# A change to a kernel

A Trainium2 kernel in Tile. Each change is traced through the code before it is run; then its result is given, and at the end why.

## The inputs

From the reference program:

~~~python
D_MODEL = 1024
BATCH = 1
SEQ = 256
DEPTH = 2
D_MIX = D_MODEL
D_RG = D_MIX // 2
RG_BLOCKS = 8
RG_BLOCK_W = D_RG // RG_BLOCKS
CONV_W = 4
RG_C = 8.0
GLA_HEADS = 4
GLA_VD = D_MIX - D_RG
GLA_KD = GLA_VD // 2
GLA_DK = GLA_KD // GLA_HEADS
GLA_DV = GLA_VD // GLA_HEADS
GLA_RANK = 16
GLA_TAU = 16.0
GLA_CHUNK = 64
D_IN = 2 * D_RG + 2 * GLA_KD + 2 * GLA_VD + GLA_RANK
D_FF = 2816
N_EXPERTS = 8
TOP_K = 2
N_DENSE = (DEPTH + 1) // 2
N_MOE = DEPTH // 2
EPS = 1e-6
DEPTH_2 = 1
GRID_W = 64
CTX_LEN = 256
HEAD_DIM = 64
A_HEADS = 4
R_HEADS = 4
R_DK = 64
R_DV = 128
A_QK = A_HEADS * 2 * HEAD_DIM
A_V = A_HEADS * 2 * HEAD_DIM
R_QK = R_HEADS * R_DK
R_V = R_HEADS * R_DV
D_IN_2 = 2 * A_QK + A_V + 2 * R_QK + 2 * R_V
D_MIX_2 = A_V + R_V
Q_BLOCK = 128
RET_CHUNK = 128
ROPE_BASE = 10000.0
N_EXPERTS_2 = 64
N_GROUPS = 8
TOPK_GROUPS = 4
TOP_K_2 = 8
D_EXPERT = D_MODEL // 4
D_SHARED = D_MODEL // 4
ROUTED_SCALE = 2.5
MOE_BLOCK = 128
NORM_EPS = 1e-6
_drawn_inputs = setup_inputs
def setup_inputs(seed=0):
    out = dict(first_inputs(seed))
    for name, value in second_inputs(seed + 1).items():
        if name != "x":
            out[name + "_2"] = value
    return out
def setup_inputs(seed=0):
    import zlib
    import numpy as np
    out = dict(_drawn_inputs(seed))
    spreads = {}
    factors = {'rg_ba': 31.975,
     'rg_bx': 6.36,
     'lambda_q2_2': 3.128,
     'lambda_k2_2': 8.0,
     'dattn_norm_g_2': 3.303,
     'ret_norm_g_2': 3.69}
    for name, (base, spread) in spreads.items():
        noise = np.random.default_rng([zlib.crc32(name.encode()), seed]).standard_normal(out[name].shape)
        drawn = base * np.exp(spread * noise) if base else spread * noise
        out[name] = __import__('jax').numpy.asarray(drawn.astype(out[name].dtype))
    for name, factor in factors.items():
        out[name] = (out[name] * factor).astype(out[name].dtype)
    return out
~~~

## The kernel

This version passes the check below. Parts that the changes do not touch are left out, as marked.

~~~python
import numpy as np
from contextlib import ExitStack
import concourse.bass as bass
import concourse.tile as tile
from concourse import mybir
F32 = mybir.dt.float32
F32R = mybir.dt.float32r
I32 = mybir.dt.int32
U32 = mybir.dt.uint32
AF = mybir.ActivationFunctionType
OP = mybir.AluOpType
AX = mybir.AxisListType
PSUM = bass.MemoryType.PSUM
EPS = 1e-6
BIG = 1.0e6
NBIG = 1.0e30
N1 = 8
N2 = 64
NU = 11
NSTAT = 2
# ... lines 21 to 28 stand in the diff
EARLY = (2, 2, 2)
PAR = {}
def _cols():
    o = 0
    for name, n in (("c", 8), ("c2", 8), ("cc", 8), ("g1", 8), ("g2", 8), ("mix0", 8), ("ffn0", 8),
                    ("mix1", 8), ("ffn1", 8), ("cw0", 16), ("cw1", 16), ("cb0", 4), ("cb1", 4),
                    ("rb0", 8), ("rb1", 8), ("lam", 8), ("ret", 4), ("retb", 8), ("bg0", 2), ("bg1", 2),
                    ("gn0", 1), ("gn1", 1), ("dg", 1), ("rg", 1), ("rbias", 64)):
# ... lines 37 to 41 left out
def _ccols():
    o = 0
    for name, n in (("id", 128), ("tri", 128), ("ones", 128), ("iota", 128), ("causal", 64), ("lt8", 64),
                    ("sel", 384), ("pm", 4), ("cap", 64)):
# ... lines 46 to 71 left out
def _consts2():
# ... lines 73 to 76 left out
    parts = [np.maximum(rel, 0.0), np.maximum(-rel, 0.0), (rel >= 0) * 0.125, (rel <= 0) * 0.125, qi]
    return np.concatenate(parts, 1).astype(np.float32)
def _rope():
# ... lines 80 to 87 left out
    cc = np.stack([c, c], 2).reshape(256, 64)
    ss = np.stack([-s, s], 2).reshape(256, 64)
# ... lines 90 to 105 left out
def layout(I):
    I = {k: np.asarray(v) for k, v in I.items()}
    A = {}
    A["x"] = I["x"].reshape(256, 1024)
    A["xc"] = I["ctx_2"].reshape(256, 1024)
    def ada(w):
        return w.reshape(8, 128, 3, 2048).transpose(2, 0, 1, 3).reshape(24, 128, 2048)
# ... lines 113 to 185 left out
class Ring:
    def __init__(self, k):
        self.k, self.order, self.at = k, [], 0
        self.ready, self.raw, self.gran, self.half, self.hold = [], [], [], None, False
        self.busy = 0
    def add(self, srcs, split=True):
        self.order += [(s, split) for s in srcs]
    def load(self):
        src, split = self.order[self.at]
# ... lines 195 to 200 left out
    def ahead(self, n):
        while len(self.ready) + len(self.raw) + (self.half is not None) < n and self.at < len(self.order):
            self.load()
    def pull(self, eng=None):
# ... lines 205 to 210 left out
        w, split = self.ready.pop(0)
# ... lines 212 to 220 left out
        for _, split in self.ready + self.order[self.at:self.at + 4]:
# ... lines 222 to 225 left out
    def early(self, n, raws, eng=None, hold=None):
        hold = self.hold if hold is None else hold
# ... lines 228 to 251 left out
class K:
    def __init__(self, ctx, tc, I, out, dbg=None, stop=None):
        self.ctx, self.tc, self.nc, self.I, self.out = ctx, tc, tc.nc, I, out
        self.dbg, self.stop = dbg or {}, stop
        nc = tc.nc
        self.V, self.S, self.G, self.T = nc.vector, nc.scalar, nc.gpsimd, nc.tensor
        ctx.enter_context(tc.manual_schedule())
        self.sb = ctx.enter_context(tc.tile_pool(name="sb", bufs=1))
        self.fillers = []
        self.prep = []
    def pool(self, name, space=None):
        kw = dict(space=space) if space is not None else {}
        return self.tc.tile_pool(name=name, bufs=1, reuse_waits="tile", **kw)
# ... lines 265 to 267 left out
    def c(self, name):
        lo, hi = CST[name]
        return self.cst[:, lo:hi]
# ... lines 271 to 273 left out
    def split(self, w, eng=None):
# ... lines 275 to 277 left out
        (eng or self.V).tensor_tensor(out=lo, in0=w, in1=hi.bitcast(F32), op=OP.subtract)
# ... lines 279 to 286 left out
    def fill(self, n=1):
        other = 1 if n < 99 else 99
        while self.fillers and (n > 0 and self.ring.can_get() if self.fillers[0][0] else other > 0):
            weights, f = self.fillers.pop(0)
            f()
            n -= weights
            other -= not weights
    def setup(self, pp):
        nc, sb, V, S = self.nc, self.sb, self.V, self.S
        I = self.I
# ... lines 297 to 317 left out
        self.ones = self.c("ones")
# ... lines 319 to 323 left out
        V.tensor_scalar(out=nv, in0=v, scalar1=-1.0, scalar2=None, op0=OP.mult)
        V.tensor_tensor(out=al, in0=v, in1=nv, op=OP.max)
        S.activation(out=e, in_=al, func=AF.Exp, scale=-1.0)
        V.tensor_scalar(out=a, in0=e, scalar1=2.0, scalar2=None, op0=OP.add)
        V.reciprocal(out=s, in_=a)
        V.tensor_tensor(out=s, in0=s, in1=e, op=OP.mult)
        V.tensor_tensor(out=s2, in0=s, in1=s, op=OP.mult)
        V.tensor_scalar(out=a, in0=s2, scalar1=1.0 / 17, scalar2=1.0 / 15, op0=OP.mult, op1=OP.add)
# ... lines 332 to 334 left out
        V.tensor_tensor(out=a, in0=a, in1=s, op=OP.mult)
        V.tensor_scalar(out=m, in0=nv, scalar1=0.0, scalar2=None, op0=OP.max)
        self.sp = sb.tile([128, n], F32, name="sp")
        V.scalar_tensor_tensor(out=self.sp, in0=a, scalar=2.0, in1=m, op0=OP.mult, op1=OP.add)
        self.sp2 = sb.tile([128, 8], F32, name="sp2")
        V.tensor_scalar(out=self.sp2, in0=self.sp[:, :8], scalar1=2.0, scalar2=None, op0=OP.mult)
        self.nsp4 = sb.tile([128, 8], F32, name="nsp4")
        V.tensor_scalar(out=self.nsp4, in0=self.sp[:, :8], scalar1=-4.0, scalar2=None, op0=OP.mult)
        self.lg = sb.tile([128, 12], F32, name="lg")
        V.tensor_scalar(out=self.lg, in0=self.sp[:, 8:20], scalar1=-1.0, scalar2=None, op0=OP.mult)
        self.rbh = sb.tile([128, 16], F32, name="rbh")
        lo = PAR["rb0"][0]
        V.tensor_scalar(out=self.rbh, in0=self.par[:, lo:lo + 16], scalar1=0.5, scalar2=None, op0=OP.mult)
        self.gnh = sb.tile([128, 4], F32, name="gnh")
        lo = PAR["gn0"][0]
        V.tensor_scalar(out=self.gnh[:, 0:2], in0=self.par[:, lo:lo + 2], scalar1=0.5, scalar2=None, op0=OP.mult)
        V.tensor_scalar(out=self.gnh[:, 2:3], in0=self.p("dg"), scalar1=0.8, scalar2=None, op0=OP.mult)
        V.tensor_scalar(out=self.gnh[:, 3:4], in0=self.p("rg"), scalar1=0.5, scalar2=None, op0=OP.mult)
        pr = pp.tile([128, 2, 64], F32, name="lpr")
        V.tensor_tensor(out=pr, in0=lq[:, 0:2], in1=lq[:, 2:4], op=OP.mult)
        l2 = pp.tile([128, 2], F32, name="l2")
        V.reduce_sum(out=l2, in_=pr, axis=AX.X)
        S.activation(out=l2, in_=l2, func=AF.Exp)
        self.nlam = sb.tile([128, 1], F32, name="nlam")
        V.tensor_tensor(out=self.nlam, in0=l2[:, 1:2], in1=l2[:, 0:1], op=OP.subtract)
        lam_init = 0.8 - 0.6 * float(np.exp(-0.3 * 0))
        V.tensor_scalar(out=self.nlam, in0=self.nlam, scalar1=-lam_init, scalar2=None, op0=OP.add)
    def ada_start(self, l):
        sb = self.sb
# ... lines 364 to 369 left out
        T = self.T
# ... lines 371 to 384 left out
    def ada_cols(self, st, b, al):
        T, V, sb = self.T, self.V, self.sb
# ... lines 387 to 394 left out
        if b == 0:
# ... lines 396 to 399 left out
            if st["modc"] is not None:
                st["Ac"] = sb.tile([128, 8], F32, name="Ac")
                V.scalar_tensor_tensor(out=st["Ac"], in0=st["modc"][:, 8:16], scalar=1.0, in1=self.p(nm), op0=OP.add, op1=OP.mult)
# ... lines 403 to 416 left out
    def ada_jobs(self, st, bs, ps, tag=("a", 1), tag2=("t", 1)):
        def al(shape, tag=tag):
            return ps.tile(shape, F32, name="ada", tag=tag[0], bufs=tag[1])
        def al2(shape):
            return al(shape, tag2)
        jobs, rest = [], []
# ... lines 423 to 435 left out
    def msq(self):
        return self.sb.tile([128, 8], F32, name="msq", tag="msq", bufs=4)
    def norm(self, x, xn, ss=None, junk=None):
        V, S = self.V, self.S
        v = self.msq()
        if ss is None:
            ss = self.msq()
            sq = xn if junk is None else junk
            S.activation(out=sq[:, 0], in_=x[:, 0], func=AF.Square, scale=1.0 / 32, accum_out=ss[:, 0:1])
            V.scalar_tensor_tensor(out=sq[:, 1], in0=x[:, 1], scalar=1.0 / 1024, in1=x[:, 1], op0=OP.mult, op1=OP.mult, accum_out=ss[:, 1:2])
            V.tensor_scalar(out=v[:, 0:2], in0=ss[:, 0:2], scalar1=EPS, scalar2=None, op0=OP.add)
        else:
            V.scalar_tensor_tensor(out=v[:, 0:2], in0=ss[:, 0:4:2], scalar=EPS, in1=ss[:, 1:4:2], op0=OP.add, op1=OP.add)
        r = self.rms(v[:, 0:2], 2)
        self.ring.early(1, 0)
        self.scaled(x, xn, r)
    def scaled(self, x, xn, r):
        V, S = self.V, self.S
        S.activation(out=xn[:, 0, 0:512], in_=x[:, 0, 0:512], func=AF.Copy, scale=r[:, 0:1])
        V.tensor_scalar(out=xn[:, 1], in0=x[:, 1], scalar1=r[:, 1:2], scalar2=None, op0=OP.mult)
        S.activation(out=xn[:, 0, 512:1024], in_=x[:, 0, 512:1024], func=AF.Copy, scale=r[:, 0:1])
    def act_tiles(self):
        hi = self.sb.tile([128, 8, 256], F32R, name="acth", tag="acth", bufs=2)
        lo = self.sb.tile([128, 8, 256], F32R, name="actl", tag="actl", bufs=2)
        return hi, lo
    def put(self, ps, A, B, hi, lo, on_act):
        V, S = self.V, self.S
# ... lines 463 to 471 left out
    def flip_xn(self, xn, ps, tags, dp):
        tag, bufs = tags[dp]
        b = ps.tile([128, 2, 256], F32, name="tps", tag=tag, bufs=bufs)
        for t in range(2):
            for k in range(2):
                d = 2 * dp + k
                self.T.transpose(b[:, k, 128 * t:128 * t + 128], xn[:, t, 128 * d:128 * d + 128], self.ident)
        return b
    def to_T(self, xn, A, B, ps, tags, banks=None):
        hi, lo = self.act_tiles()
        V, S = self.V, self.S
# ... lines 483 to 494 left out
        def parts(dp):
            c = slice(2 * dp, 2 * dp + 2)
            S.copy(hi[:, c], tt[dp])
            V.tensor_tensor(out=lo[:, c], in0=tt[dp], in1=hi[:, c].bitcast(F32), op=OP.subtract)
# ... lines 499 to 509 left out
    def proj_T(self, h, ps, w2s=None, after=()):
# ... lines 511 to 524 left out
        for half in range(2):
# ... lines 526 to 532 left out
    def proj_tok256(self, h, ps, w2s, after=()):
# ... lines 534 to 546 left out
    def w_out(self, cat, y, gate, half, ss=None, after=()):
        for cc in range(2):
# ... lines 549 to 572 left out
    def add_gated(self, y, gate, t, cc, ss=None):
        V = self.V
        s = self.sb.tile([128, 512], F32, name="gty", tag="gty", bufs=1)
        V.tensor_tensor(out=s, in0=y, in1=gate[:, 512 * cc:512 * cc + 512], op=OP.mult)
        xs = self.x[:, t, 512 * cc:512 * cc + 512]
        V.tensor_tensor(out=xs, in0=xs, in1=s, op=OP.add)
        if ss is not None:
            self.S.activation(out=y, in_=xs, func=AF.Square, scale=1.0 / 32, accum_out=ss[:, 2 * t + cc:2 * t + cc + 1])
    def mixer(self, l, st, h, jobs):
        nc, V, S, T, sb, I = self.nc, self.V, self.S, self.T, self.sb, self.I
        flat = "p a b -> p (a b)"
        with self.pool("mx") as mp, self.pool("mxp", PSUM) as ps:
# ... lines 585 to 603 left out
            fl = mp.tile([128, 128], F32R, name="fl")
# ... lines 605 to 622 left out
            for ct in range(4):
                S.activation(out=u[:, ct], in_=up[:, ct, 0:256], func=AF.Identity,
                             scale=cw[:, ct:ct + 1], bias=cb[:, ct:ct + 1])
# ... lines 626 to 686 left out
            for kk in range(2):
                for ct in range(4):
                    S.activation(out=th[kk][:, ct], in_=gb[2 * kk + ct // 2][:, ct % 2], func=AF.Tanh, scale=0.5,
                                 bias=self.rbh[:, 8 * l + 4 * kk + ct:8 * l + 4 * kk + ct + 1])
# ... lines 691 to 706 left out
            for ct in range(4):
                S.activation(out=a[:, ct], in_=th[0][:, ct], func=AF.Exp, scale=self.nsp4[:, 4 * l + ct:4 * l + ct + 1],
                             bias=self.nsp4[:, 4 * l + ct:4 * l + ct + 1])
            for ct in range(4):
                S.activation(out=th[0][:, ct], in_=th[0][:, ct], func=AF.Tanh, scale=self.sp2[:, 4 * l + ct:4 * l + ct + 1],
                             bias=self.sp2[:, 4 * l + ct:4 * l + ct + 1])
# ... lines 713 to 783 left out
            half = [[a[:, 4 * i:4 * i + 4] for a in cat] for i in range(2)]
            self.w_out(half[0], y, st["gm"], 0)
            self.heads_T(ps, sg, self.gnh[:, l:l + 1], half[1], "t", 1)
            ss = self.msq()
# ... lines 788 to 792 left out
        return ss
    def head_norm(self, sq, po, sg, mult=True):
        V = self.V
        ss = self.sb.tile([128, 8], F32, name="hss", tag="hss", bufs=1)
        V.reduce_sum(out=ss, in_=sq.rearrange("p t (a b) -> p (t a) b", a=4), axis=AX.X)
        v = self.msq()
        V.tensor_scalar(out=v, in0=ss, scalar1=1.0 / 128, scalar2=EPS, op0=OP.mult, op1=OP.add)
# ... lines 800 to 803 left out
        for t in range(2):
            src = sg[:, t] if mult else po[t]
            V.tensor_tensor(out=sg[:, t].rearrange("p (a b) -> p a b", a=4), in0=src.rearrange("p (a b) -> p a b", a=4),
                            in1=r[:, 4 * t:4 * t + 4].unsqueeze(2).broadcast_to([128, 4, 128]), op=OP.mult)
    def heads_T(self, ps, src, gain, cat, tag, bufs):
        V, S, T = self.V, self.S, self.T
        for j in range(2):
            b = ps.tile([128, 2, 256], F32, name="hT", tag=tag, bufs=bufs)
            for i in range(2):
                for t in range(2):
                    c = 2 * j + i
                    T.transpose(b[:, i, 128 * t:128 * t + 128], src[:, t, 128 * c:128 * c + 128], self.ident)
            hi, lo = cat[0][:, 2 * j:2 * j + 2], cat[1][:, 2 * j:2 * j + 2]
            S.activation(out=hi, in_=b, func=AF.Copy, scale=gain)
# ... lines 818 to 824 stand in the diff
        def second(u, G):
            b = ps.tile([128, 2, 2, 128], F32, name="gT", tag="t", bufs=tbufs)
            for f in range(2):
                for t in range(2):
                    T.transpose(b[:, f, t], G[t][:, 128 * f:128 * f + 128], self.ident)
            gh = pool.tile([128, 2, 256], F32R, name="gh", tag="gh", bufs=min(2, nu))
            gl = pool.tile([128, 2, 256], F32R, name="glo", tag="glo", bufs=min(2, nu))
            bf = b.rearrange("p f t k -> p f (t k)")
            S.copy(gh, bf)
            V.tensor_tensor(out=gl, in0=bf, in1=gh.bitcast(F32), op=OP.subtract)
            def mul(t, cc, f, w2):
                self.mm3(y[t][cc], (gh[:, f, 128 * t:128 * t + 128], gl[:, f, 128 * t:128 * t + 128]),
                         (w2[0][:, 512 * cc:512 * cc + 512], w2[1][:, 512 * cc:512 * cc + 512]),
                         u == 0 and f == 0, u == nu - 1 and f == 1)
# ... lines 839 to 844 left out
            return mul if u == nu - 1 else go
        for u in range(nu):
            hb = [ps.tile([128, 512], F32, name="fh", tag="h", bufs=2) for _ in range(2)]
            go = None
            for half in range(2):
                for g in range(2):
                    w2 = self.granule()
                    for k in range(2):
                        d = 4 * half + 2 * g + k
# ... lines 854 to 863 stand in the diff
                S.activation(out=s, in_=hb[t][:, 0:256], func=AF.Silu)
                gt = pool.tile([128, 256], F32, name="G", tag="G", bufs=2 * min(2, nu))
                V.tensor_tensor(out=gt, in0=s, in1=hb[t][:, 256:512], op=OP.mult)
                G.append(gt)
            if go is not None:
                go()
            pend = (u, G)
            self.fill(nfill)
        yield
        mul = second(*pend)
        self.ring.hold = True
        ws = self.ring.granules(2)
        for t in range(2):
            for cc in range(2):
# ... lines 878 to 880 left out
                finish(t, cc, y[t][cc])
        self.ring.hold = False
    def gather_jobs(self, mp, ps, blocks, moe):
        V, S, T = self.V, self.S, self.T
        xnh, xnl, A, B, pos, gate = [moe[k] for k in ("xnh", "xnl", "A", "B", "pos", "gate")]
        nb = len(blocks)
        light = [len(blk) > 1 for blk in blocks]
        R = {}
# ... lines 889 to 894 left out
                        V.tensor_scalar(out=P[:, t, o:o + n], in0=self.c("iota")[:, :n], scalar1=pos[:, t, col:col + 1],
                                        scalar2=None, op0=OP.is_equal)
# ... lines 897 to 899 left out
        def turned():
# ... lines 901 to 908 left out
            gp = ps.tile([128, 2], F32, name="gp", tag="t", bufs=2)
# ... lines 910 to 919 left out
        def place():
            def tile(shape, dt, tag):
                return self.sb.tile(shape, dt, name="xe", tag=tag, bufs=2)
            c = [slice(128 * j, 128 * j + 128) for j in range(nb)]
            if all(light):
                a = tile([128, 8, 256], F32, "acth")
                R["x"], R["at"] = [a[:, :, c[j]] for j in range(nb)], [(a, None, slice(0, 128 * nb), slice(0, 128 * nb))]
            elif not any(light):
                hi, lo = self.act_tiles()
                R["x"], R["at"] = [(hi[:, :, c[j]], lo[:, :, c[j]]) for j in range(nb)], [(hi, lo, slice(0, 128 * nb), slice(0, 128 * nb))]
            else:
                a, w = tile([128, 8, 128], F32, "actl"), tile([128, 2, 8, 128], F32R, "acth")
                R["x"] = [a if light[j] else (w[:, 0], w[:, 1]) for j in range(nb)]
                R["at"] = [(a, None, slice(0, 128), c[j]) if light[j] else (w[:, 0], w[:, 1], slice(0, 128), c[j]) for j in range(nb)]
        def part(d):
# ... lines 935 to 937 left out
            for t in range(2):
                for xx in (xnh, xnl):
                    T.matmul(b, xx[:, t, 128 * d:128 * d + 128], R["P"][:, t, :n], start=i == 0, stop=i == 3,
                             skip_group_check=True)
                    i += 1
            last = R.pop("last", None)
            for hi, lo, to, c in R["at"]:
                if lo is not None:
                    R["last"] = self.put(b[:, c], A[:, d:d + 1], B[:, d:d + 1], hi[:, d, to], lo[:, d, to], True)
                elif nb == len(R["at"]) or d % 2 == 0:
                    V.tensor_scalar(out=hi[:, d, to], in0=b[:, c], scalar1=A[:, d:d + 1], scalar2=B[:, d:d + 1], op0=OP.mult, op1=OP.add)
                else:
                    S.activation(out=hi[:, d, to], in_=b[:, c], func=AF.Identity, bias=B[:, d:d + 1], scale=A[:, d:d + 1])
            if last is not None:
                last()
# ... lines 953 to 959 stand in the diff
        pend = None
        def slot():
            if urgent:
                urgent.pop(0)()
            elif prep:
                prep.pop(0)()
        def second(st):
            G, u, y = st["G"], st["u"], st["y"]
            def flip():
# ... lines 969 to 971 left out
                if st["light"]:
                    st["g"] = mp.tile([128, 2, 128], F32, name="ghf", tag="gh", bufs=2)
                    S.copy(st["g"], b)
                else:
                    gh = mp.tile([128, 2, 128], F32R, name="gh", tag="gh", bufs=2)
                    gl = mp.tile([128, 2, 128], F32R, name="glo", tag="glo", bufs=2)
                    S.copy(gh, b)
                    V.tensor_tensor(out=gl, in0=b, in1=gh.bitcast(F32), op=OP.subtract)
# ... lines 980 to 999 left out
        def scatter(st, last=False):
            y, PT, j = st["y"], st["R"]["PT"], st["j"]
# ... lines 1002 to 1004 left out
            for cc in range(2):
                c = slice(512 * cc, 512 * cc + 512)
                yg.append(self.sb.tile([128, 2, 256], F32, name="yg", tag="putt", bufs=3).rearrange("p a b -> p (a b)"))
                V.tensor_tensor(out=yg[cc], in0=y[cc], in1=moe["gf"][:, c], op=OP.mult)
                S.copy(yh[:, c], yg[cc])
            for cc in range(2):
                c = slice(512 * cc, 512 * cc + 512)
                V.tensor_tensor(out=yl[:, c], in0=yg[cc], in1=yh[:, c].bitcast(F32), op=OP.subtract)
            def job(cc, t):
                c = slice(512 * cc, 512 * cc + 512)
# ... lines 1015 to 1018 left out
                if last:
                    tail(t, cc, b)
            return [lambda cc=cc, t=t: job(cc, t) for cc in range(2) for t in range(2)]
        for gi, blocks in enumerate(groups):
            nxt = None
            while prep:
# ... lines 1025 to 1030 stand in the diff
                light = len(blk) > 1
                x = R["x"][j]
                y = [ps.tile([128, 512], F32, name="ey", tag="y", bufs=4) for _ in range(2)]
                for u in range(nu):
                    hb = ps.tile([128, 512], F32, name="eh", tag="h", bufs=2)
                    go = None
# ... lines 1037 to 1039 left out
                    for half in range(2):
                        if light:
                            w = [self.ring.get(), self.ring.get()]
                        for k in range(4):
                            d = 4 * half + k
# ... lines 1045 to 1054 left out
                            if nu == 1 and go is not None and light and not pend["light"] and d in HALF2:
# ... lines 1056 to 1060 left out
                    if nu == 1 and go is not None and not pend["light"]:
# ... lines 1062 to 1065 left out
                    V.scalar_tensor_tensor(out=G, in0=hb[:, 256:512], scalar=R["gs"][:, j:j + 1], in1=si, op0=OP.mult, op1=OP.mult)
                    if go is not None:
                        go()
                        if nu == 1:
                            self.ring.early(2, 0)
                        if pend["u"] == nu - 1:
                            urgent += scatter(pend)
                    pend = dict(G=G, u=u, y=y, light=light, R=R, j=j)
            R = nxt
        while urgent:
            urgent.pop(0)()
        flip, go = second(pend)
        flip()
        while prep:
            prep.pop(0)()
        go()
        for f in scatter(pend, True):
            f()
    def dense_fallback(self, n, src, gtab, moe, ps):
        tc, nc, V, S, T = self.tc, self.nc, self.V, self.S, self.T
# ... lines 1086 to 1092 stand in the diff
                    d = 2 * dp + k
                    for t in range(2):
                        o = b[:, k, 128 * t:128 * t + 128]
                        mm(o, xnh[:, t, 128 * d:128 * d + 128].bitcast(F32), self.ident, start=True, stop=False, skip_group_check=True)
                        mm(o, xnl[:, t, 128 * d:128 * d + 128].bitcast(F32), self.ident, start=False, stop=True, skip_group_check=True)
                    S.activation(out=h[:, d], in_=b[:, k], func=AF.Identity, bias=B[:, d:d + 1], scale=A[:, d:d + 1])
            ga = fp.tile([128, 2, 1], F32, name="ga")
            sh = fp.tile([128, 2, n], F32, name="gsh")
            w = fp.tile([128, 2048], F32, name="wfb")
            si = fp.tile([128, 256], F32, name="sfb")
            G = fp.tile([128, 2, 256], F32, name="Gfb")
            gT = fp.tile([128, 2, 128], F32, name="gTfb")
            with tc.For_i(0, n) as i:
                def load(k):
                    nc.sync.dma_start(w, src[bass.ds(i, 1), k].rearrange("o p n -> p (o n)"))
                V.tensor_copy(ga, gtab[:, :, 0:1])
                V.tensor_copy(sh[:, :, :n - 1], gtab[:, :, 1:])
                V.tensor_copy(gtab[:, :, :n - 1], sh[:, :, :n - 1])
                hb = [ps.tile([128, 512], F32, name="fbh", tag="h", bufs=2) for _ in range(2)]
                for half in range(2):
                    load(half)
                    for t in range(2):
                        for k in range(4):
                            d = 4 * half + k
# ... lines 1117 to 1131 left out
    def xn_parts(self, xn, xnh, xnl, t):
        self.S.copy(xnh[:, t], xn[:, t])
        self.V.tensor_tensor(out=xnl[:, t], in0=xn[:, t], in1=xnh[:, t].bitcast(F32), op=OP.subtract)
# ... lines 1135 to 1138 left out
        S, V, w = self.S, self.V, self.rw
# ... lines 1140 to 1142 left out
        V.tensor_tensor(out=wl, in0=w, in1=wh.bitcast(F32), op=OP.subtract)
        return wh, wl
    def router(self, rp, ps, wh, wl, n, h):
        S, V, T = self.S, self.V, self.T
        b = ps.tile([128, 512], F32, name="lgT", tag="t", bufs=2)
        for d in range(8):
            for i, (a, k) in enumerate(((wh, 0), (wh, 1), (wl, 0))):
# ... lines 1150 to 1152 left out
        S.copy(lT, b[:n, :256])
# ... lines 1154 to 1157 left out
    def rank8(self, rp, v):
        V = self.V
        s = [128, 2, 8, 8]
        o, e = v.unsqueeze(2).broadcast_to(s), v.unsqueeze(3).broadcast_to(s)
        gt = rp.tile(s, F32, name="rgt", tag="rgt", bufs=1)
        eq = rp.tile(s, F32, name="req", tag="req", bufs=1)
        V.tensor_tensor(out=gt, in0=o, in1=e, op=OP.is_gt)
        V.tensor_tensor(out=eq, in0=o, in1=e, op=OP.is_equal)
        lt = self.c("lt8").rearrange("p (a b) -> p a b", a=8)
        for t in range(2):
            V.tensor_tensor(out=eq[:, t], in0=eq[:, t], in1=lt, op=OP.mult)
        V.tensor_tensor(out=gt, in0=gt, in1=eq, op=OP.add)
        r = rp.tile([128, 2, 8], F32, name="rank8", tag="rank8", bufs=1)
        V.reduce_sum(out=r, in_=gt, axis=AX.X)
        return r
# ... lines 1173 to 1179 stand in the diff
            xnl = mp.tile([128, 2, 1024], F32R, name="xnl")
            gate = mp.tile([128, 2, 8], F32, name="gate")
            ov = mp.tile([128, 2, 8], F32, name="ov")
            pos = mp.tile([128, 2, 8], F32, name="pos")
# ... lines 1184 to 1201 stand in the diff
                b = ps.tile([128, 2, 8], F32, name="posp", tag="t", bufs=2)
                tri, ones = self.c("tri"), self.ones
# ... lines 1204 to 1209 stand in the diff
                    S.activation(out=gate[:, t], in_=lg[:, t], func=AF.Exp, bias=nm[:, t:t + 1])
                V.tensor_tensor(out=gate, in0=gate, in1=sel, op=OP.mult)
                s = rp.tile([128, 2], F32, name="gsum")
# ... lines 1213 to 1269 stand in the diff
        mm = T.matmul
        with self.pool("m2") as mp, self.pool("m2p", PSUM) as ps:
            self.fillers += jobs(ps)
            def bank(shape, tag):
                return ps.tile(shape, F32, name="ps_" + tag, tag=tag, bufs=dict(h=2, t=1, s=2, y=2, a=1)[tag])
# ... lines 1275 to 1278 left out
            def proj(hh, w2s, f1=None, f2=None):
                b = bank([128, 2, 256], "h")
                def then(f):
# ... lines 1282 to 1285 left out
                    self.fill(1)
# ... lines 1287 to 1289 left out
            self.ring.hold = True
# ... lines 1291 to 1300 left out
            xn = mp.tile([128, 2, 1024], F32, name="xn2", tag="rv")
# ... lines 1302 to 1341 left out
            ex = mp.tile([128, 8, 128], F32, name="ex", tag="pp")
# ... lines 1343 to 1362 left out
            units = [(hd, t) for hd in range(4) for t in range(2)]
# ... lines 1364 to 1477 left out
            def gate(j):
# ... lines 1479 to 1513 left out
            ss = self.msq()
# ... lines 1515 to 1517 left out
    def moe2(self, st, ss):
        nc, tc, V, S, T, I, sb = self.nc, self.tc, self.V, self.S, self.T, self.I, self.sb
        A, B, gf = st["A2"], st["B2"], st["gf"]
        with self.pool("me") as mp, self.pool("mep", PSUM) as ps, self.pool("eg") as gp:
            xnh = mp.tile([128, 2, 1024], F32R, name="xnh")
            xnl = mp.tile([128, 2, 1024], F32R, name="xnl")
            gate = mp.tile([128, 2, 64], F32, name="gate")
            pos = mp.tile([128, 2, 64], F32, name="pos")
            perm = mp.tile([64, 64], F32, name="perm")
            order = mp.tile([1, 64], I32, name="order")
            flag = mp.tile([1, 1], I32, name="flag")
            ident = self.ident
            with self.pool("sh") as sp, self.pool("rt") as rp:
                xn = self.sb.tile([128, 2, 1024], F32, name="xn", tag="acth", bufs=2)
# ... lines 1532 to 1542 left out
                sel = rp.tile(s3, F32, name="sel")
# ... lines 1544 to 1551 left out
                gm = rp.tile([128, 2, 8], F32, name="gm_")
# ... lines 1553 to 1581 left out
                V.reduce_sum(out=s, in_=sc, axis=AX.X)
# ... lines 1583 to 1587 left out
                dg = rp.tile([64, 64], F32, name="dgk")
# ... lines 1589 to 1591 left out
                key = rp.tile([64, 1], F32, name="key")
                def slots():
                    b = ps.tile([128, 512], F32, name="cntp", tag="t", bufs=2)
                    for t in range(2):
                        T.matmul(b[:64, 0:1], mk[:, t], self.ones[:, 0:1], start=t == 0, stop=t == 1, skip_group_check=True)
                    V.tensor_copy(cnt, b[:64, 0:1])
                    V.scalar_tensor_tensor(out=key, in0=cnt, scalar=64.0, in1=pm[:, 3:4], op0=OP.mult, op1=OP.add)
                    V.scalar_tensor_tensor(out=key, in0=pm[:, 2:3], scalar=BIG, in1=key, op0=OP.mult, op1=OP.add)
                    V.tensor_scalar(out=dg, in0=ident[:64, :64], scalar1=key, scalar2=None, op0=OP.mult)
                    b = ps.tile([128, 512], F32, name="posT", tag="t", bufs=2)
# ... lines 1602 to 1616 stand in the diff
                S.copy(gT, b[:64, 0:256])
                b = ps.tile([128, 512], F32, name="ordp", tag="t", bufs=2)
                T.matmul(b[0:1, 0:64], pm[:, 0:1], perm, start=True, stop=True, skip_group_check=True)
                T.matmul(b[0:1, 64:128], cnt, perm, start=True, stop=True, skip_group_check=True)
                V.tensor_copy(order, b[0:1, 0:64])
                fl = rp.tile([1, 64], F32, name="fl")
                V.tensor_tensor(out=fl, in0=b[0:1, 64:128], in1=self.c("cap")[0:1], op=OP.is_gt)
                self.xn_parts(xn, xnh, xnl, 1)
# ... lines 1625 to 1627 left out
                for i, a in enumerate((posT, gT)):
                    for t in range(2):
                        T.matmul(b[:, i, t], a[:, 128 * t:128 * t + 128], perm, start=True, stop=True, skip_group_check=True)
                V.tensor_scalar(out=pos, in0=b[:, 1], scalar1=0.0, scalar2=BIG, op0=OP.is_equal, op1=OP.mult)
                V.tensor_tensor(out=pos, in0=pos, in1=b[:, 0], op=OP.add)
                V.tensor_copy(gate, b[:, 1])
                groups = self.groups2()
                moe = dict(xnh=xnh, xnl=xnl, A=A, B=B, pos=pos, gate=gate, gf=gf)
                jobs, R = self.gather_jobs(gp, ps, groups[0], moe)
                jobs.pop(0)()
                f1 = rp.tile([1, 1], F32, name="f1")
                V.reduce_sum(out=f1, in_=fl, axis=AX.X)
                V.tensor_copy(flag, f1)
# ... lines 1641 to 1649 left out
            fl = nc.values_load(flag[0:1, 0:1], min_val=0, max_val=64)
            with tc.If(fl > 0):
                with self.pool("fg") as fp:
                    gtab = fp.tile([128, 2, N2], F32, name="gtab")
# ... lines 1654 to 1667 left out
            with self.pool("ex") as ep:
                fg = self.sb.tile([128, 1024], F32, name="fg", tag="gm", bufs=1)
                nc.gpsimd.dma_start(fg, I["fg"][1])
                sx = self.msq()
                def tail(t, cc, b):
                    xs, i = self.x[:, t, 512 * cc:512 * cc + 512], 2 * t + cc
                    S.activation(out=b, in_=xs, func=AF.Square, scale=1.0 / 32, accum_out=sx[:, i:i + 1])
                    V.tensor_tensor(out=xs, in0=xs, in1=fg[:, 512 * cc:512 * cc + 512], op=OP.mult)
# ... lines 1676 to 1695 left out
    def units(self, src, n, between=None):
        for u in range(n + 1):
            if u < n:
                self.ring.add(src(u)[0:2])
            if u > 0:
                self.ring.add(src(u - 1)[2:3])
            if between is not None and u < n:
                between(u)
    def moe2_tiles(self, fixed):
        I, nc = self.I, self.nc
        regs = {}
        def tile_of(k, i):
            def f():
                if k < NSTAT:
                    return I["we"][k, i]
                if k not in regs:
                    regs[k] = nc.sync.value_load(self.order[0:1, k:k + 1], min_val=0, max_val=N2 - 1)
                return I["we"][bass.ds(regs[k], 1), i].rearrange("o p n -> p (o n)")
# ... lines 1714 to 1726 left out
    def run(self):
        I = self.I
        self.ring = ring = Ring(self)
        with self.pool("sp") as pp:
            self.setup(pp)
        wd, wada, wm = I["wd"], I["wada"], I["wm"]
        def dense(o, n):
            ring.add([wd[o + i] for i in range(n)])
        def ada(l, b):
            return [wada[24 * l + 8 * b + d] for d in range(8)]
# ... lines 1737 to 1741 left out
        ring.add(ada(0, 0), split=False)
        extra = ada(0, 1) + ada(0, 2)
# ... lines 1744 to 1746 left out
        with self.pool("a0", PSUM) as ps, self.pool("n0") as np_:
            xn = np_.tile([128, 2, 1024], F32, name="xn")
            self.norm(self.x, xn)
            jobs = self.ada_jobs(st0, (0,), ps, ("a", 1), ("a", 1))
# ... lines 1751 to 1755 left out
            h = self.to_T(xn, st0["A1"], st0["B1"], ps, None, banks)
        ss = self.mixer(0, st0, h, lambda ps: self.ada_jobs(st0, (1, 2), ps))
# ... lines 1758 to 1761 left out
        extra = ada(1, 0)
        self.units(lambda u: [wd[FFN + 3 * u + i] for i in range(3)], NU,
                   lambda u: (ring.add(extra[:1], split=False), extra[:1] and extra.pop(0)))
        extra = ada(1, 1) + ada(1, 2)
        mixed(WIN[1], extra, PER)
        mixed(WOUT[1], extra, PERO)
        with self.pool("f0") as fp, self.pool("f0p", PSUM) as ps:
            with self.pool("n1") as np_:
                xn = np_.tile([128, 2, 1024], F32, name="xn")
                self.norm(self.x, xn, ss)
                h = self.to_T(xn, st0["A2"], st0["B2"], ps, [("y", 4)] * 4)
            self.fillers += self.ada_jobs(st1, (0,), ps)
            gf = st0["gf"]
            ss = self.msq()
            for _ in self.ffn(h, NU, ps, lambda t, cc, y: self.add_gated(y, gf, t, cc, ss), fp, 1, 1):
                pass
            self.dump("xf0", self.x)
            with self.pool("n2") as np_:
# ... lines 1780 to 1787 stand in the diff
            return
        extra = ada(2, 1) + ada(2, 2)
        mixed(WIN2, extra, (2, 2, 2, 2, 1, 1, 1, 1, 1, 1, 1, 1))
        dense(WOUT2, 4)
        st2 = self.ada_start(2)
        with self.pool("hc") as hp:
            hcf = hp.tile([128, 8, 256], F32, name="hcf")
            hc, sx, su = self.moe1(st1, st2, ss, hcf)
        self.units(lambda u: [wd[SHARED + i] for i in range(3)], 1)
        self.moe2_tiles(True)
        ss = self.mixer2(st2, lambda ps: self.ada_jobs(st2, (1, 2), ps), hc, sx, su)
        if self.stop == "xm2":
            return
        self.moe2(st2, ss)
    def dump_h(self, name, h):
        if name in self.dbg:
            t = self.sb.tile([128, 2048], F32, name="dmp", tag="ring", bufs=RING)
# ... lines 1805 to 1810 left out
    arrays, I = {}, {}
# ... lines 1812 to 1814 left out
        I[name] = nc.dram_tensor(f"in_{name}_dram", a.shape, mybir.dt.from_np(a.dtype), kind="ExternalInput").ap()
# ... lines 1816 to 1821 left out
~~~

## The check

Each version is built for the chip and then run in the instruction-level simulator with its race detector on. The run must end, and the outputs must be finite and agree with the reference within bounds. A version can fail by a data race, a semaphore race, a deadlock, NaN or inf, wrong values, a read of memory that it has not written, or a refusal by the build. The simulator fills memory that was never written with NaN and refuses most reads of bytes that still belong to an earlier tile. Tile gives a tile its slot at its first write; tiles of one tag take their slots in the order in which the code first writes them, while other ready work may be reordered; a deadlock over slots is found when the kernel is built. The race detector takes semaphore waits and drains, with what follows from them, as order. Queue order serves between TensorE's matmuls and transposes, except in the row-tile case below; on another engine it does not order a compute instruction's write after an earlier compute instruction's read, whatever the distance. It also counts as data races, when nothing orders them, two engines on one PSUM bank and 32-partition quadrant, reads included; two matmuls from different row tiles of one tiling mode into one bank and quadrant; and two Pool instructions in which different Q7 cores both read or both write the same 16 partitions, the cores being counted from each operand's start partition. A wait on an engine's compute instruction covers its earlier compute instructions. Most reads of SBUF or PSUM bytes last written under another tensor's name are refused, padding included.

## Change 1, to the kernel above

~~~diff
--- before.py
+++ after.py
@@ -21,8 +21,9 @@
 NHEAVY = 8
 RING = 7
 NSPLIT = 4
-MID = 2
+MID = (5, 6)
 EARLY2 = (3, 5)
+FILL1 = (3, 3)
 HALF2 = (5, 6)
 AHEAD = 5
 PER, PERO = (1, 1, 1, 2, 2, 2, 2, 2, 2, 1), (0, 0, 0, 0)
@@ -818,7 +819,7 @@
             f = "p a b -> p (a b)"
             V.scalar_tensor_tensor(out=lo.rearrange(f), in0=b.rearrange(f), scalar=gain,
                                    in1=hi.bitcast(F32).rearrange(f), op0=OP.mult, op1=OP.subtract)
-    def ffn(self, h, nu, ps, finish, pool, nfill, tbufs, mid=()):
+    def ffn(self, h, nu, ps, finish, pool, nfill, tbufs, mid={}):
         V, S, T = self.V, self.S, self.T
         y = [[ps.tile([128, 512], F32, name="fy", tag="y", bufs=4) for _ in range(2)] for _ in range(2)]
         pend = None
@@ -854,10 +855,10 @@
                         for t in range(2):
                             self.mm3(hb[t], (h[0][:, d, 128 * t:128 * t + 128], h[1][:, d, 128 * t:128 * t + 128]),
                                      (w2[0][:, 512 * k:512 * k + 512], w2[1][:, 512 * k:512 * k + 512]), d == 0, d == 7)
+                        if d in mid:
+                            mid[d]()
                     if half == 0 and g == 1 and pend is not None:
                         go = second(*pend)
-                    for f in mid[2 * half + g:2 * half + g + 1]:
-                        f()
             G = []
             for t in range(2):
                 s = pool.tile([128, 256], F32, name="si", tag="si", bufs=2)
@@ -953,7 +954,7 @@
             if d == 7 and "last" in R:
                 R.pop("last")()
         return [first] + [lambda d=d: part(d) for d in range(8)] + [turned], R
-    def experts(self, groups, nu, moe, gp, mp, ps, R, extra, tail):
+    def experts(self, groups, nu, moe, gp, mp, ps, R, extra, tail, lead=()):
         V, S, T = self.V, self.S, self.T
         mm = T.matmul
         urgent, prep = [], []
@@ -1025,6 +1026,8 @@
                 prep.pop(0)()
             if gi + 1 < len(groups):
                 prep, nxt = self.gather_jobs(gp, ps, groups[gi + 1], moe)
+                if gi == 0:
+                    prep = list(lead) + prep
             else:
                 prep = extra
             for j, blk in enumerate(blocks):
@@ -1086,7 +1089,7 @@
         xnh, xnl, A, B, gf = [moe[k] for k in ("xnh", "xnl", "A", "B", "gf")]
         mm = T.matmul
         with self.pool("fb") as fp:
-            h = self.sb.tile([128, 8, 256], F32, name="hfb", tag="acth", bufs=2)
+            h = self.sb.tile([128, 8, 256], F32, name="hfb", tag="actl", bufs=2)
             for dp in range(4):
                 b = ps.tile([128, 2, 256], F32, name="fbt", tag="t", bufs=2)
                 for k in range(2):
@@ -1173,7 +1176,7 @@
     def moe1(self, st, st2, ss, hcf):
         nc, tc, V, S, T, I = self.nc, self.tc, self.V, self.S, self.T, self.I
         A, B = st["A2"], st["B2"]
-        with self.pool("me") as mp, self.pool("mep", PSUM) as ps:
+        with self.pool("me") as mp, self.pool("mep", PSUM) as ps, self.pool("eg") as gp:
             self.ring.hold = True
             self.fillers += self.ada_jobs(st2, (0,), ps, ("y", 4), ("y", 4))
             xnh = mp.tile([128, 2, 1024], F32R, name="xnh")
@@ -1184,18 +1187,17 @@
             flag = mp.tile([1, 1], I32, name="flag")
             with self.pool("rt") as rp:
                 xn = rp.tile([128, 2, 1024], F32, name="xn")
+                self.norm(self.x, xn, ss)
                 wh, wl = self.router_parts(rp, 8)
-                self.norm(self.x, xn, ss)
-                self.fill(3)
+                self.fill(FILL1[0])
                 h = self.to_T(xn, A, B, ps, [("y", 4)] * 4)
-                xc = rp.tile([128, 2, 1024], F32, name="xc")
+                xc = self.sb.tile([128, 2, 1024], F32, name="xc", tag="acth", bufs=2)
                 nc.gpsimd.dma_start(xc, I["xc"].rearrange("(t p) d -> p t d", p=128))
                 lgp = self.router(rp, ps, wh, wl, 8, h)
-                for t in range(2):
-                    self.xn_parts(xn, xnh, xnl, t)
+                self.xn_parts(xn, xnh, xnl, 0)
                 lg = rp.tile([128, 2, 8], F32, name="lg")
                 S.copy(lg, lgp)
-                self.fill(3)
+                self.fill(FILL1[1])
                 rank = self.rank8(rp, lg)
                 sel = rp.tile([128, 2, 8], F32, name="sel")
                 V.tensor_scalar(out=sel, in0=rank, scalar1=2.0, scalar2=None, op0=OP.is_lt)
@@ -1204,6 +1206,18 @@
                 T.matmul(b[:, 0], tri, sel[:, 0], start=True, stop=True, skip_group_check=True)
                 T.matmul(b[:, 1], ones, sel[:, 0], start=True, stop=False, skip_group_check=True)
                 T.matmul(b[:, 1], tri, sel[:, 1], start=False, stop=True, skip_group_check=True)
+                out_ = rp.tile([128, 2, 8], F32, name="unsel")
+                V.tensor_scalar(out=out_, in0=sel, scalar1=-BIG, scalar2=BIG, op0=OP.mult, op1=OP.add)
+                V.tensor_tensor(out=pos, in0=b, in1=out_, op=OP.add)
+                groups = [[((2 * g, 128),), ((2 * g + 1, 128),)] for g in range(N1 // 2)]
+                moe = dict(xnh=xnh, xnl=xnl, A=A, B=B, pos=pos, gate=gate, gf=st["gf"])
+                jobs, R = self.gather_jobs(gp, ps, groups[0], moe)
+                jobs.pop(0)()
+                self.xn_parts(xn, xnh, xnl, 1)
+                V.tensor_scalar(out=ov, in0=b, scalar1=128.0, scalar2=None, op0=OP.is_ge)
+                V.tensor_tensor(out=ov, in0=ov, in1=sel, op=OP.mult)
+                on = rp.tile([128, 1], F32, name="on")
+                V.reduce_sum(out=on, in_=ov.rearrange("p a b -> p (a b)"), axis=AX.X)
                 nm = rp.tile([128, 2], F32, name="nm")
                 V.tensor_reduce(out=nm, in_=lg, axis=AX.X, op=OP.max, negate=True)
                 for t in range(2):
@@ -1213,57 +1227,49 @@
                 V.reduce_sum(out=s, in_=gate, axis=AX.X)
                 V.reciprocal(out=s, in_=s)
                 V.tensor_tensor(out=gate, in0=gate, in1=s.unsqueeze(2).broadcast_to([128, 2, 8]), op=OP.mult)
-                V.tensor_scalar(out=sel, in0=sel, scalar1=-BIG, scalar2=BIG, op0=OP.mult, op1=OP.add)
-                V.tensor_tensor(out=pos, in0=b, in1=sel, op=OP.add)
-                V.tensor_scalar(out=ov, in0=b, scalar1=128.0, scalar2=None, op0=OP.is_ge)
-                V.tensor_scalar(out=sel, in0=sel, scalar1=0.0, scalar2=None, op0=OP.is_equal)
-                V.tensor_tensor(out=ov, in0=ov, in1=sel, op=OP.mult)
-                on = rp.tile([128, 1], F32, name="on")
-                V.reduce_sum(out=on, in_=ov.rearrange("p a b -> p (a b)"), axis=AX.X)
+                for i, f in enumerate(jobs):
+                    f()
+                    if i == 2:
+                        fb = ps.tile([128, 512], F32, name="flp", tag="t", bufs=2)
+                        T.matmul(fb[0:1, 0:1], on, ones[:, 0:1], start=True, stop=True)
+                        V.tensor_copy(flag, fb[0:1, 0:1])
+                    self.fill(1)
                 self.fill(99)
-                fb = ps.tile([128, 512], F32, name="flp", tag="t", bufs=2)
-                T.matmul(fb[0:1, 0:1], on, ones[:, 0:1], start=True, stop=True)
-                V.tensor_copy(flag, fb[0:1, 0:1])
                 self.norm(xc, xc, junk=hcf.rearrange("p (t d) n -> p t (d n)", t=2))
-                for dp in range(4):
-                    b = self.flip_xn(xc, ps, [("y", 4)] * 4, dp)
-                    for k in range(2):
-                        d = 2 * dp + k
-                        S.activation(out=hcf[:, d], in_=b[:, k], func=AF.Identity, bias=st2["Bc"][:, d:d + 1], scale=st2["Ac"][:, d:d + 1])
-            groups = [[((2 * g, 128),), ((2 * g + 1, 128),)] for g in range(N1 // 2)]
-            moe = dict(xnh=xnh, xnl=xnl, A=A, B=B, pos=pos, gate=gate, gf=st["gf"])
-            with self.pool("eg") as gp:
-                jobs, R = self.gather_jobs(gp, ps, groups[0], moe)
-                for f in jobs:
-                    f()
-                self.ring.hold = False
-                self.ring.ahead(RING)
-                fl = nc.values_load(flag[0:1, 0:1], min_val=0, max_val=2048)
-                with tc.If(fl > 0):
-                    with self.pool("fg") as fp:
-                        gtab = fp.tile([128, 2, N1 * NU], F32, name="gtab")
-                        V.tensor_tensor(out=ov, in0=ov, in1=gate, op=OP.mult)
-                        for t in range(2):
-                            V.tensor_copy(gtab[:, t].rearrange("p (a b) -> p a b", b=NU),
-                                          ov[:, t].unsqueeze(2).broadcast_to([128, N1, NU]))
-                        self.dense_fallback(N1 * NU, I["wm"], gtab, moe, ps)
-                with self.pool("ex") as ep:
-                    fg = self.sb.tile([128, 1024], F32, name="fg", tag="gm", bufs=1)
-                    nc.gpsimd.dma_start(fg, I["fg"][0])
-                    out = {}
-                    def parts(k):
-                        if k == 0:
-                            out["hc"] = self.act_tiles()
-                        c = slice(4 * k, 4 * k + 4)
-                        S.copy(out["hc"][0][:, c], hcf[:, c])
-                        V.tensor_tensor(out=out["hc"][1][:, c], in0=hcf[:, c], in1=out["hc"][0][:, c].bitcast(F32), op=OP.subtract)
-                    sx, su = self.msq(), self.msq()
-                    def tail(t, cc, b):
-                        xs, i = self.x[:, t, 512 * cc:512 * cc + 512], 2 * t + cc
-                        S.activation(out=b, in_=xs, func=AF.Square, scale=1.0 / 32, accum_out=sx[:, i:i + 1])
-                        V.tensor_tensor(out=xs, in0=xs, in1=fg[:, 512 * cc:512 * cc + 512], op=OP.mult)
-                        S.activation(out=b, in_=xs, func=AF.Square, scale=1.0 / 32, accum_out=su[:, i:i + 1])
-                    self.experts(groups, NU, moe, gp, ep, ps, R, [lambda k=k: parts(k) for k in range(2)], tail)
+            def context(dp):
+                b = self.flip_xn(xc, ps, [("t", 2)] * 4, dp)
+                for k in range(2):
+                    d = 2 * dp + k
+                    S.activation(out=hcf[:, d], in_=b[:, k], func=AF.Identity, bias=st2["Bc"][:, d:d + 1], scale=st2["Ac"][:, d:d + 1])
+            lead = [lambda dp=dp: context(dp) for dp in range(4)]
+            self.ring.hold = False
+            self.ring.ahead(RING)
+            fl = nc.values_load(flag[0:1, 0:1], min_val=0, max_val=2048)
+            with tc.If(fl > 0):
+                with self.pool("fg") as fp:
+                    gtab = fp.tile([128, 2, N1 * NU], F32, name="gtab")
+                    V.tensor_tensor(out=ov, in0=ov, in1=gate, op=OP.mult)
+                    for t in range(2):
+                        V.tensor_copy(gtab[:, t].rearrange("p (a b) -> p a b", b=NU),
+                                      ov[:, t].unsqueeze(2).broadcast_to([128, N1, NU]))
+                    self.dense_fallback(N1 * NU, I["wm"], gtab, moe, ps)
+            with self.pool("ex") as ep:
+                fg = self.sb.tile([128, 1024], F32, name="fg", tag="gm", bufs=1)
+                nc.gpsimd.dma_start(fg, I["fg"][0])
+                out = {}
+                def parts(k):
+                    if k == 0:
+                        out["hc"] = self.act_tiles()
+                    c = slice(4 * k, 4 * k + 4)
+                    S.copy(out["hc"][0][:, c], hcf[:, c])
+                    V.tensor_tensor(out=out["hc"][1][:, c], in0=hcf[:, c], in1=out["hc"][0][:, c].bitcast(F32), op=OP.subtract)
+                sx, su = self.msq(), self.msq()
+                def tail(t, cc, b):
+                    xs, i = self.x[:, t, 512 * cc:512 * cc + 512], 2 * t + cc
+                    S.activation(out=b, in_=xs, func=AF.Square, scale=1.0 / 32, accum_out=sx[:, i:i + 1])
+                    V.tensor_tensor(out=xs, in0=xs, in1=fg[:, 512 * cc:512 * cc + 512], op=OP.mult)
+                    S.activation(out=b, in_=xs, func=AF.Square, scale=1.0 / 32, accum_out=su[:, i:i + 1])
+                self.experts(groups, NU, moe, gp, ep, ps, R, [lambda k=k: parts(k) for k in range(2)], tail, lead)
         return out["hc"], sx, su
     def mixer2(self, st, jobs, hc, sx, su):
         nc, V, S, T, sb, I = self.nc, self.V, self.S, self.T, self.sb, self.I
@@ -1602,15 +1608,16 @@
                     T.matmul(b[:64, 0:256], mk[:, 0], tri2, start=True, stop=False, skip_group_check=True)
                     T.matmul(b[:64, 128:256], mk[:, 1], tri2[:, 0:128], start=False, stop=True, skip_group_check=True)
                     S.copy(posT, b[:64, 0:256])
+                def ranks():
+                    b = ps.tile([128, 512], F32, name="keyr", tag="t", bufs=2)
+                    T.matmul(b[:64, 0:64], self.ones[:64, :64], dg, start=True, stop=True)
+                    V.tensor_scalar(out=dg, in0=b[:64, 0:64], scalar1=key, scalar2=None, op0=OP.is_gt)
+                    rk = rp.tile([64, 1], F32, name="rk")
+                    V.reduce_sum(out=rk, in_=dg, axis=AX.X)
+                    V.tensor_scalar(out=perm, in0=self.c("iota")[:64, :64], scalar1=rk, scalar2=None, op0=OP.is_equal)
+                sh = self.ffn(h, 1, ps, lambda t, cc, y: self.add_gated(y, gf, t, cc), sp, 0, 2, {MID[0]: slots, MID[1]: ranks})
+                next(sh)
                 self.xn_parts(xn, xnh, xnl, 0)
-                sh = self.ffn(h, 1, ps, lambda t, cc, y: self.add_gated(y, gf, t, cc), sp, 0, 2, MID * [lambda: None] + [slots])
-                next(sh)
-                b = ps.tile([128, 512], F32, name="keyr", tag="t", bufs=2)
-                T.matmul(b[:64, 0:64], self.ones[:64, :64], dg, start=True, stop=True)
-                V.tensor_scalar(out=dg, in0=b[:64, 0:64], scalar1=key, scalar2=None, op0=OP.is_gt)
-                rk = rp.tile([64, 1], F32, name="rk")
-                V.reduce_sum(out=rk, in_=dg, axis=AX.X)
-                V.tensor_scalar(out=perm, in0=self.c("iota")[:64, :64], scalar1=rk, scalar2=None, op0=OP.is_equal)
                 b = ps.tile([128, 512], F32, name="gtp", tag="t", bufs=2)
                 for t in range(2):
                     T.transpose(b[:64, 128 * t:128 * t + 128], sc[:, t], ident)
@@ -1780,8 +1787,8 @@
                 xn = np_.tile([128, 2, 1024], F32, name="xn")
                 self.norm(self.x, xn, ss)
                 h = self.to_T(xn, st1["A1"], st1["B1"], ps, [("y", 4)] * 4)
-        self.units(lambda u: [wm[u, i] for i in range(3)], N1 * NU,
-                   lambda u: ring.add(ada(2, 0), split=False) if u == 0 else None)
+        ring.add(ada(2, 0), split=False)
+        self.units(lambda u: [wm[u, i] for i in range(3)], N1 * NU)
         ss = self.mixer(1, st1, h, lambda ps: self.ada_jobs(st1, (1, 2), ps))
         self.dump("xm1", self.x)
         if self.stop == "xm1":
~~~

### Trace

1. Hunks in order.
 - Constants: `MID = (5, 6)`, new `FILL1 = (3, 3)`.
 - `ffn`: `mid` becomes a dict keyed by `d`, called after each `d`. PSUM tags `h`, `t`, `y`.
 - `experts`: new `lead`, put before group 1's gather jobs in `prep`.
 - `dense_fallback`: `hfb` goes from tag `acth` to `actl`.
 - `moe1`: `eg` pool opened at the top, `norm` before `router_parts`, `xc` moved from `rt` to `sb` tag `acth`, `pos`/`ov` computed earlier, group 0's gather inside `rt`, the context transposes become lead jobs on tag `t`.
 - `moe2`: `ranks` runs in the shared FFN at d=6, and `xn_parts(…, 0)` moves after `next(sh)`.
 - `run`: `ada(2, 0)` goes in the ring before all expert tiles.

2. `mid` by hand. `d = 4 * half + 2 * g + k` runs 0..7. The old list had `slots` at index 2, so half 1, g 0, after d=5. The new key 5 fires after d=5 as well. Key 6 fires after d=6, between `mm3` for d=6 and d=7. The other `ffn` call takes the default `{}`, and `d in mid` is false for each trip. Any reader of `MID` in omitted lines cannot be checked.

3. Do `slots` and `ranks` fit in PSUM? `moe2`'s shared FFN holds y 4, h 2, and t 2: eight banks. `slots` takes `cntp` and then `posT`. `cntp` is last read by `V.tensor_copy(cnt, b[:64, 0:1])`. `ranks` takes `keyr`, which can reuse that slot. The open accumulation in `hb[t]` lies in the `h` banks, so `start=True` on `keyr` clears other bits only. Closed.

4. Who writes what `ranks` reads? `key` and `dg` are written in `slots`, one d earlier. `ranks` overwrites `dg` on Vector after TensorE has read it. The Vector operation also reads `keyr`, the product of that matmul, so the true dependence orders the overwrite. `perm` is written before its first reader, the `ordp` matmul. One PSUM input per Vector instruction holds.

5. `xn_parts(xn, xnh, xnl, 0)` after `next(sh)`: does anything in the FFN read `xnh`? It reads `h`, `w2` and `G`, and nowhere `xnh`. The first `xnh` readers are the gather parts and the fallback, both later. `xn` stays live to `xn_parts(…, 1)` in either order. Closed.

6. `acth` in `moe1`, two slots of 8 KiB. First writes in order: `h[0]` from `to_T` takes slot P; `xc` by DMA takes Q; group 0's `hi` from `place` needs a release of P; group 1's `hi` needs Q. `h` is last read by `self.router(rp, ps, wh, wl, 8, h)`, before any gather part, so P is free. `[128, 2, 1024]` F32 is 8192 bytes, as is `[128, 8, 256]`.

7. Does group 1 wait on Q for ever? `xc` is last read by the four `context` jobs. `prep = list(lead) + prep` puts them at positions 0..3, and group 1's `first` at 4. `slot()` pops from the front, and `while prep: prep.pop(0)()` drains any remainder before group 1's blocks. So `xc`'s last read is issued before the write that needs Q. `gather_jobs` is called earlier, but a slot is given at first write. Group 2 then takes P after group 0's blocks. The cycle does not form.

8. What of the fallback? In the `If`, P holds group 0's `hi` and Q holds `xc`, both live. An `acth` tile there would have found no slot. It is now `tag="actl"`: `actl` holds group 0's `lo` and the dead `h[1]`. One slot is free for `hfb`, same 8 KiB. After the block, group 1's `lo` has the slot `hfb` gave up. In `moe2`, `h[1]` is dead once the shared FFN ends and at most one `actl` tile belongs to `groups[0]`. Closed both times.

9. Routing arithmetic. Old: `sel` was overwritten by `BIG - BIG*sel`, then turned back by `is_equal 0.0`. New: `out_` receives it, and `sel` stays 0/1. `pos = b + out_`, `ov = (b >= 128) * sel`, `gate = gate * sel`: identical values. `on` is reduced before the matmul that reads it, and `out_` is written before `pos`.

10. Bank `posp` (tag `t`, 2 slots) is read by `pos`, then, after `jobs.pop(0)()`, by `ov`. Even one `t` tile taken in `first` would have the other slot. The parts come after `ov`.

11. Does `first` read `gate`, not written yet at `jobs.pop(0)()`? The printed lines of it build `P` from `iota` and `pos`. The `gp` tile of width 2, one column per block like `R["gs"]`, is taken in `turned`, the last job, which runs after `gate` is normalised. The rest of `first` is left out, so this rests on the printed part. `xnh`/`xnl` half 1 is written before `part(0)`.

12. The loop: `jobs` has nine entries, eight parts and `turned`. After i=2 (`part(2)`), `flp` takes a `t` slot. `R["last"]` from part 2 is pending; does it hold part 2's PSUM tile? The body of `put` is left out. With `b` of part 2 in slot 0 and `flp` in slot 1, part 3 needs a free slot before `last()` is called; `flp` is last read by `V.tensor_copy(flag, fb[0:1, 0:1])`, ahead of part 3, so its slot serves and even a deferred read of the bank would not stall. An affine result minus `hi` needs a staged value, and `sb` has a three-slot `putt` tag of just that kind, which points to SBUF. The tag of a part's tile is also left out; `y` is full in `experts`, so `t` is the fit. No printed line shows a stall.

13. `fill(1)` runs between the parts, with ada tiles on `y`. No other `y` tile is live after `to_T`, and experts' `y` comes after `fill(99)`. `st2["Ac"]` and `Bc` come from these fillers and are read first in `context`, after `fill(99)`.

14. `context` in `experts` takes one `t` bank per job; Scalar's two activations read it at once. `hcf` is junk output in `norm(xc, …)` earlier, then rewritten per `d` by Scalar; Tile tracks that overlap. The final `parts(0)`/`parts(1)` read `hcf` as the last group's `extra`, after all four contexts. All eight `d` are covered: 2*dp+k = 0..7. `st2["Bc"]` is `[128, 8]` style, bias `[128, 1]`, legal.

15. Ring order. Before: two expert tiles, eight ada tiles, then the rest, while the ada jobs were still consumed first in `moe1`. Now: eight unsplit ada, then expert tiles in unchanged mutual order. Within each kind the order is the same, and the demand is ada first, so the new order matches it more directly. `norm`'s `early(1, 0)` asks for no raws; the bodies of `early` and `can_get` are left out. Fill demand of 3 + 3 + 9 + 99 covers eight weights.

16. Space: `rt` loses 8 KiB per partition for `xc`, and gains `unsel` (64 bytes) and coexistence with `eg`. The total cannot be formed; `moe2` already holds `eg` with `sh` and `rt`. Pools still close last-in first-out, `rt` inside `eg`.

17. Flag: `V.tensor_copy(flag, fb[0:1, 0:1])` precedes `values_load`. The fallback reads `ov` and `gate` from `me`, both final. `fp` and `ep` open after `rt` closes.

18. Weighing: no fault is shown. The riskiest new access is `xc` held in `acth` across group 0 while group 1's operands want the slot; `prep = list(lead) + prep` closes it, with `hfb`'s move to `actl` beside it. What remains open is unseen code in `first`, `put` and the ring. The forecast is that the version passes.

Verdict before the run: it passes the check (chance of passing: 83 in 100).

### Result

The version passed the check.

## Why change 1 passed

A near version deadlocked:

~~~text
DeadlockException: Deadlock detected!
Tile hfb_4273 (needed by I-4262, BassTileConditionalBlock from kernel.py::1248) is waiting for a slot of tag 'acth' of pool 'sb' (bufs=2); all of that tag's slots are held by acth_4088, xc_4011.
If the tiles on a line above must be live at the same time, raise bufs= for their tag or give some of them another tag.
  line 1824, in kernel: with tile.TileContext(nc) as tc:
~~~

From that version to this one:

~~~diff
--- before.py
+++ after.py
@@ -1090,5 +1090,5 @@
         mm = T.matmul
         with self.pool("fb") as fp:
-            h = self.sb.tile([128, 8, 256], F32, name="hfb", tag="acth", bufs=2)
+            h = self.sb.tile([128, 8, 256], F32, name="hfb", tag="actl", bufs=2)
             for dp in range(4):
                 b = ps.tile([128, 2, 256], F32, name="fbt", tag="t", bufs=2)
~~~

The easiest place to break was the fallback's tile `hfb` inside `with tc.If(fl > 0)`. The change moves `xc` from pool `rt` to tag `acth` of pool `sb`, which has `bufs=2`. It also moves the reads of `xc` by `flip_xn` into the `lead` jobs, which run in `experts`, after the `If`. Group 0's gathered tile `hi`, also `acth`, is written before the `If` and read after it; every block in `moe1` has length one, so `place` takes it from `act_tiles`. Both slots are therefore live across the `If`.

The near version left `hfb` on `acth`. Its message says that `hfb_4273` waits for a slot of `acth`, all held by `acth_4088` and `xc_4011`. Their last readers come after the conditional block that needs the slot, so neither can be released first.

`tag="actl"` prevents this. Of that tag's two slots one holds group 0's `lo`; the other held `h[1]`, dead after `router`. `hfb` takes that one and gives it up before group 1.

`prep = list(lead) + prep` keeps the next use of `acth` right: the four `context` jobs finish with `xc` before group 1's gather writes its tile.

The rule, from the message and the check's text: a tile needs a free slot at its first write, and the build refuses a cycle.

On a chip. No chip run of this version is shown, and a pass in the simulator leaves that open.

The trace in hindsight. The forecast was right. Step 8 decided it: it found group 0's `hi` and `xc` live across the `If` and named `tag="actl"` as the line that leaves a slot, which is what the near version's message shows. Step 7 closed the companion risk, with four `context` jobs ahead of group 1's gather. Steps 11, 12 and 15 rested on left-out lines: the rest of `first`, the body of `put` with the tag of a part's tile, and the ring's methods; step 12's guess at `putt` and `t` is not confirmed by the printed code. The pass settles for the checker that none of these stalls or races, and that the space left unsummed in step 16 fits.

To carry over. When a change moves a long-lived tile onto a shared tag and delays its last read past a conditional block, count that tag's live tiles at every first write in between, the fallback's included.
